# A change to a kernel

A Trainium2 kernel in raw Bass for eight cores. Each change is traced through the code before it is run; then its result is given, and at the end why.

## The inputs

From the reference program:

~~~python
D_MODEL = 1024
BATCH = 1
SEQ = 512
DEPTH = 2
GRID_W = 64
CTX_LEN = 256
N_MIXERS = 4
MIX_CONV = 0
MIX_POOL = 1
MIX_MLA = 2
MIX_CHUNK = 3
BRANCH = D_MODEL
EPS = 1e-6
CONV_WIDTH = 31
POOL_WINDOWS = (2, 4, 8, 16)
POOL_GROUP = BRANCH // len(POOL_WINDOWS)
MLA_HEADS = D_MODEL // 128
MLA_NOPE = 128
MLA_ROPE = 64
MLA_V = 128
MLA_Q_RANK = 3 * D_MODEL // 8
MLA_KV_RANK = D_MODEL // 4
MLA_KVC = MLA_KV_RANK + MLA_ROPE
MLA_SCALE = (MLA_NOPE + MLA_ROPE) ** -0.5
ROPE_THETA = 10000.0
Q_BLOCK = 128
CHUNK = 128
CHUNK_GROUPS = 8
CHUNK_GC = BRANCH // CHUNK_GROUPS
DEPTH_2 = 1
SB_HEADS = 16
SB_HEAD_DIM = 64
SB_WIDTH = SB_HEADS * SB_HEAD_DIM
RET_HEADS = 4
RET_QK_DIM = 256
RET_V_DIM = 2 * RET_QK_DIM
RET_QK_WIDTH = RET_HEADS * RET_QK_DIM
RET_V_WIDTH = RET_HEADS * RET_V_DIM
N_BRANCH = 2
BLOCK = 128
D_FF = -(-8 * D_MODEL // (3 * 256)) * 256
ROPE_BASE = 10000.0
N_MOD = 6
IN_WIDTH = 3 * SB_WIDTH + 2 * RET_QK_WIDTH + 2 * RET_V_WIDTH + N_BRANCH * D_MODEL
def setup_inputs(seed=0):
    out = dict(first_inputs(seed))
    for name, value in second_inputs(seed + 1).items():
        if name != "x":
            out[name + "_2"] = value
    return out
def setup_inputs(seed=0):
    import zlib
    import numpy as np
    out = dict(_drawn_inputs(seed))
    spreads = {}
    factors = {'norm_g': 3.2,
     'b_mod': 5.792,
     'cv_db': 8.0,
     'cv_ln_g': 7.122,
     'cv_ln_b': 8.0,
     'pl_scale': 5.311,
     'g_norm1_2': 13.561,
     'b_branch_2': 62.926,
     'g_norm2_2': 13.07,
     'g_final_2': 8.145}
    for name, (base, spread) in spreads.items():
        noise = np.random.default_rng([zlib.crc32(name.encode()), seed]).standard_normal(out[name].shape)
        drawn = base * np.exp(spread * noise) if base else spread * noise
        out[name] = jnp.asarray(drawn.astype(out[name].dtype))
    for name, factor in factors.items():
        out[name] = (out[name] * factor).astype(out[name].dtype)
    return out
~~~

## The kernel

This version passes the check below. Parts that the changes do not touch are left out, as marked.

~~~python
from contextlib import ExitStack
import numpy as np
import concourse.bass as bass
from concourse import mybir
P = 128
N_CORES = 8
D = 1024
T = 512
OWN = T // N_CORES
KB = D // P
TB = T // P
TILE_W = 256
# ... lines 13 to 25 left out
GROUPS = 4
# ... lines 27 to 35 left out
N_SB = N_POOL_OUT + 4
WIDE = ("sk", "sv", "rk")
STEPS = ("own_h", "late", "late_sum", "late_turn", "pick_h", "split", "scores", "after", "attend", "gain2", "rope", "gates", "ret_scores", "turn_h", "mix_h", "drain", "head_squares",
         "head_norm", "norm2", "final")
def plan():
    items = [("pick_h",), ("sk", 0), ("own_h",), ("sv", 0), ("late_sum", 3), ("sq", 0), ("late_turn", 8), ("split", 2), ("sq", 1), ("br", 0), ("scores", 0), ("late", 2)]
    fill = [("br", 1), ("br", 2), ("br", 3), ("rg", 0), ("rg", 1), ("rg", 2)]
    for g in range(GROUPS - 1):
        items += [("split", 2 * g + 3), ("late", 2), ("sk", g + 1), ("late", 2), ("after", g), fill[2 * g], ("attend", g)]
        items += [("split", 2 * g + 4), ("late", 2), ("sv", g + 1), fill[2 * g + 1], ("late_sum", 4 + g), ("scores", g + 1), ("late_turn", 9 + g)]
        items += [("late", 2)] if g < 2 else []
    items += [("rope",), ("gain2",), ("split", 9), ("rk", 0), ("after", 3), ("rq", 0), ("attend", 3), ("gates", "br")]
    items += [("split", 10), ("rk", 1), ("psb", 0), ("rq", 1), ("rg", 3), ("ret_scores", 0), ("split", 11), ("rk", 2), ("psb", 1)]
    items += [("rk", 3), ("ret_scores", 1), ("ret_scores", 2), ("turn_h", 0), ("ret_scores", 3)] + [("turn_h", q) for q in range(1, 4)]
    items += [("mix_h", q) for q in range(4)]
    items += [("rv", 0), ("gates", "rg"), ("rv", 1), ("head_squares", 0), ("rv", 2), ("head_squares", 1), ("head_norm", 0),
              ("rv", 3), ("head_squares", 2), ("head_norm", 1), ("drain",), ("head_squares", 3), ("head_norm", 2),
              ("pret", 0, 0), ("head_norm", 3), ("pret", 1, 0), ("pret", 0, 1), ("pret", 1, 1), ("drain",)]
    items += [("out", 0), ("out", 1), ("drain",), ("norm2",)]
    items += [("ff", j) for j in range(FFB // 2)]
    items += [("ffo", u, i) for u in range(2) for i in range(3)] + [("drain",), ("final",)]
    return items
PLAN = plan()
TILES = [(item, part) for item in PLAN if item[0] not in STEPS for part in range(1 if item[0] in WIDE else 2)]
N_TILES = N_SB + len(TILES)
TILE_NO = {item: N_SB + i for i, (item, part) in enumerate(TILES) if part == 0}
WIDE_NO = {item: w for w, item in enumerate(i for i in PLAN if i[0] in WIDE)}
WIDE_TILE = [TILE_NO[item] for item in WIDE_NO]
PARTS = {"pret": 2, "ffo": 3}
def unit_of(item):
    return item[:2] if item[0] in PARTS else item
def is_first(item):
    return item[0] not in PARTS or item[2] == 0
def is_last(item):
    return item[0] not in PARTS or item[2] == PARTS[item[0]] - 1
UNIT_NO = {}
for _item in PLAN:
    if _item[0] not in WIDE and _item[0] not in STEPS and is_last(_item):
        UNIT_NO[unit_of(_item)] = len(UNIT_NO)
N_BANKS = 4
UNIT_BANK, UNIT_BEFORE, _in_bank = {}, {}, {}
for _item in PLAN:
    _u = unit_of(_item)
    if _item[0] not in WIDE and _item[0] not in STEPS and is_first(_item):
        _order = sorted(range(N_BANKS if UNIT_NO[_u] >= UNIT_NO[("rv", 0)] else 2), key=lambda i: _in_bank.get(i, -1))
        if _item[0] == "sq":
            _order = [2 + _item[1]]
        UNIT_BANK[_u], UNIT_BEFORE[_u] = _order[0], _in_bank.get(_order[0])
        _in_bank[_order[0]] = UNIT_NO[_u]
OWN_KB = KB // 2
def own_blocks(item, part):
    kb = FFB - 2 * KB if item[0] == "ffo" and is_last(item) else KB
    return min(OWN_KB, kb - OWN_KB * part)
def tile_floats(n):
    if n < N_SB or TILES[n - N_SB][0][0] in WIDE:
        return KB * TILE_W
    return own_blocks(*TILES[n - N_SB]) * 2 * TILE_W
RAW_SLOTS = 17
# ... lines 94 to 104 stand in the diff
def chunk_tile(chunk):
    return 2 + (chunk - N_FIRST) // 4
def raw_slot(n):
    return RAW_SLOT[n]
DMA_LOW = tuple(range(N_CONV + 3, N_CONV + 12))
RAW_USE, RAW_BEFORE = [], []
_uses = {}
for _n in range(N_TILES):
    _slot = raw_slot(_n)
    RAW_BEFORE.append(_uses[_slot][-1] if _slot in _uses else None)
    _uses.setdefault(_slot, []).append(_n)
    RAW_USE.append(len(_uses[_slot]))
MOD_G = 512
N_MOD_GROUPS = 12 * D // MOD_G
MOD_CHUNKS = 4
N_CHUNKS = MOD_CHUNKS * N_MOD_GROUPS
FIRST_GROUPS = 4
N_FIRST = MOD_CHUNKS * FIRST_GROUPS
FIRST_RING = 8
CHUNK_RING = 3
EARLY_RING = 5
MOD_SETS = ((0, 1), (1, 1), (2, 1), (3, 1), (4, 2), (6, 4), (10, 2), (12, 4), (16, 2), (18, 2), (20, 2), (22, 2))
MAX_SET = 4
M_CONV_GATE, M_POOL_NORM, M_POOL_GATE, M_MIX_NORM = (i + 1 for i in range(4, 8))
LATE_GROUP = 10
N_EARLY = MOD_CHUNKS * LATE_GROUP
N_LATE = N_CHUNKS - N_EARLY
def reads_of(g):
    return MOD_CHUNKS * g if g <= LATE_GROUP else N_EARLY + (g - LATE_GROUP) // 2
def set_of(g):
    return max(i for i, (first, _) in enumerate(MOD_SETS) if first <= g)
PAD_C = 31
PAD_W = 2 * PAD_C + 1
COLS = {}
_at = 0
for _name, _n in (("norm_g", 16), ("b_mod", 48), ("b_ada", 48), ("cv_db", 8), ("cv_ln_g", 8),
                  ("cv_ln_b", 8), ("pl_scale", 8), ("g_norm1", 8), ("g_norm2", 8), ("g_final", 8),
                  ("b_branch", 16), ("c", 8), ("c_2", 8), ("dw", 8 * CONV_W)):
    COLS[_name] = _at
    _at += _n
N_COLS = _at
C_MEAN, C_EYE, C_NTRI, C_NONE, C_POOL = (P * i for i in range(5))
C_SEL = C_POOL + 4 * 16
N_CONST = C_SEL + 2 * MAX_SET
O_SEL = 0
O_MASK = O_SEL + N_CORES
O_ROPE = O_MASK + TB * OWN
N_OWN_CONST = O_ROPE + 2 * OWN
def build_program(nc, w_stream, mod_stream, x_in, cols_in, const_in, rope_in, own_in, decay_in, out):
    with ExitStack() as ctx:
# ... lines 155 to 160 left out
        def sem(name):
            return ctx.enter_context(nc.semaphore(name))
        K = 1024
# ... lines 164 to 234 left out
        sbk = blocks(place("sbk", v1, 2 * T, F32), T)
# ... lines 236 to 244 left out
        rk = [blocks(place(f"rk_{i}", v1 + 4 * K * i, 2 * T, F32), T) for i in range(2)]
# ... lines 246 to 259 left out
        ps = ctx.enter_context(nc.psum_tensor("ps", [P, 2, 2, T], F32))
        at_ps = ctx.enter_context(nc.psum_tensor("at_ps", [P, 4, T], F32))
        ps_tok = ps[:, :, :, :].rearrange("p s m (h c) -> p s (m h) c", c=TILE_W)
        own_ps = [ps[:, s, m, 0:TILE_W] for s in (1, 0) for m in range(2)]
# ... lines 264 to 268 left out
        hk_banks = [[at_ps[:, r, :] for r in range(2)] if q == 2 else [ps[:, 0, r, :] for r in range(2)] for q in range(4)]
# ... lines 270 to 307 left out
        kv_first, kv_second, sbq_done = sem("kv_first_half"), sem("kv_second_half"), sem("sbq_done")
        z_done, stick_step, stick_ln = sem("z_done"), sem("stick_step"), sem("stick_ln")
        sp_split, after_done, a_exp = sem("sp_split"), sem("after_done"), sem("a_exp")
# ... lines 311 to 350 left out
            return first_chunk[c % FIRST_RING // 4][:, c % 4]
        def set_ps(n):
            return at_ps[:, 3, TILE_W:TILE_W + 4 * n].rearrange("p (s h i) -> p s h i", s=2, h=2)
        def set_cols(t, first, n):
            if first < FIRST_GROUPS:
                return t[:, 0:16].rearrange("p (h k) -> p k h", h=2)[:, 2 * first:2 * first + 2, :].unsqueeze(3)
            return t[:, 4 * first:4 * (first + n)].rearrange("p (i h s) -> p s h i", h=2, s=2)
        def out_bank(n):
            return 1 - n % 2 if n >= N_POOL_OUT else n % 2
        GRP_OUT = [ps[:, 0, m, :] for m in range(2)] + [at_ps[:, i, :] for i in range(4)] + [ps[:, 1, m, :] for m in range(2)]
        HALF = (slice(0, TILE_W), slice(TILE_W, T))
        def last_out(n, h):
            return [ps[:, out_bank(n), m, 0:TILE_W] if h == 0 else at_ps[:, 1 + m, 0:TILE_W] for m in range(2)]
        def last_stat(n, h):
            return at_ps[:, 0, 0:TILE_W] if h == 0 else ps[:, out_bank(n), 0, TILE_W:T]
        def raw_free(engine, n):
            if n < N_SB:
                split_done(engine, n)
            elif n in WIDE_TILE:
                split_done(engine, N_SB + WIDE_TILE.index(n))
            else:
                engine.wait_ge(tile_done, n + 1)
        slot_opens = {2: (h_lo_ready, 8 * 4), 3: (h_lo_ready, 8 * 5), 4: (h_lo_ready, 8 * 5), 5: (x_picked, N_CORES), 6: (x_picked, N_CORES)}
        slot_opens |= {i: (tile_done, TILE_NO[("rk", 2 + i % 2)] + 1) for i in range(7, 11)}
        slot_opens |= {i: (hk_turned, KB) for i in range(11, 15)}
        slot_opens |= {15: (s_decayed, RET_HEADS), 16: (mix_done, KB // 2)}
        block = ctx.enter_context(nc.Block())
        @block.sync
        def _(sp):
            sp.dma_start(cols[:, :], cols_in).then_inc(cols_in_s, 16)
            sp.dma_start(x_sb[:, 0:2, :], x_in[:, 0:2, :]).then_inc(x_in_s[0], 16)
            sp.dma_start(c_stage[:, :], const_in).then_inc(const_in_s, 16)
            for i in range(1, 4):
                sp.dma_start(x_sb[:, 2 * i:2 * i + 2, :], x_in[:, 2 * i:2 * i + 2, :]).then_inc(x_in_s[i], 16)
            def first_half(n):
                sp.dma_start(raw_at[n][:, 0:1024], w_stream[n, :, 0:1024]).then_inc(first_w_in[n], 16)
            def second_half(n):
                sp.dma_start(raw_at[n][:, 1024:2048], w_stream[n, :, 1024:2048]).then_inc(w_landed[n], 16)
            first_half(0)
            for c in range(N_FIRST):
                if c == 2 * MOD_CHUNKS:
                    first_half(1)
                if c == 3 * MOD_CHUNKS:
                    second_half(0)
                    second_half(1)
                if c >= FIRST_RING:
                    sp.wait_ge(mod_read, c - FIRST_RING + 1)
                sp.dma_start(first_slot(c), mod_stream[c // MOD_CHUNKS, c % MOD_CHUNKS]).then_inc(first_in[c % FIRST_RING], 16)
# ... lines 399 to 405 stand in the diff
                sp.dma_start(raw_at[slot][:, 0:floats], w_stream[n, :, 0:floats]).then_inc(w_landed[slot], 16)
            def load_chunk(c):
                slot = (c - N_FIRST) % EARLY_RING
                if c >= N_FIRST + EARLY_RING:
                    sp.wait_ge(mod_read, c - EARLY_RING + 1)
                else:
                    sp.wait_ge(mods_ready, FIRST_GROUPS)
                sp.dma_start(early_chunk[slot], mod_stream[c // MOD_CHUNKS, c % MOD_CHUNKS]).then_inc(chunk_in[slot], 16)
            load(2)
            load(3)
            for c in range(N_FIRST, N_FIRST + EARLY_RING):
                load_chunk(c)
            for n in range(4, N_TILES):
                load(n)
                for c in range(N_FIRST, N_EARLY - EARLY_RING):
                    if chunk_tile(c) == n - 2:
                        load_chunk(c + EARLY_RING)
        @block.gpsimd
        def _(pool):
            nc.gpsimd.memset(csil[:, :, :], 0.0).then_inc(csil_zeroed, 1)
            nc.gpsimd.memset(one_col[:, :], 0.0).then_inc(one_col_done, 1)
            pool.wait_ge(one_col_done, 1)
            nc.gpsimd.memset(one_col[:, PAD_C:PAD_C + 1], 1.0).then_inc(one_col_done, 1)
            for i, n in enumerate(DMA_LOW):
                pool.wait_ge(w_negated, i + 1)
                pool.dma_start(w_lo[:, n % 2].bitcast(F32), w_raw[:, n % 2], accum_op=ALU.add).then_inc(lo_added[n % 2], 16)
            for c in range(N_EARLY, N_CHUNKS):
                slot = (c - N_FIRST) % CHUNK_RING
                if c >= N_EARLY + CHUNK_RING:
                    pool.wait_ge(late_step, c - CHUNK_RING - N_EARLY + 1)
                else:
                    pool.wait_ge(mod_read, N_EARLY)
                pool.dma_start(mod_chunk[:, slot], mod_stream[c // MOD_CHUNKS, c % MOD_CHUNKS]).then_inc(late_in[slot], 16)
        @block.tensor
        def _(pe):
            def three(out_ap, a_hi, a_lo, b_hi, b_lo, start, stop, inc=None):
                nc.tensor.matmul(out_ap, a_hi, b_hi, start=start, stop=False, skip_group_check=True)
                nc.tensor.matmul(out_ap, a_hi, b_lo, start=False, stop=False, skip_group_check=True)
                last = nc.tensor.matmul(out_ap, a_lo, b_hi, start=False, stop=stop, skip_group_check=True)
                if inc is not None:
                    last.then_inc(inc, 1)
            def split_ready(n):
                high_done(pe, n)
                split_done(pe, n)
            def tile(n, slot, src_hi, src_lo, before_block=None, ks=range(KB), first=True, last=True, finish=True,
                     quarter=None, half_done=None, every=4):
                bank = out_bank(n)
                if n != 2:
                    split_ready(n)
                if before_block is None:
# ... lines 456 to 458 left out
                for i, (m, k) in enumerate(steps):
                    if before_block is not None and m == 0:
                        before_block(k)
                    if quarter is not None and i and i % every == 0:
# ... lines 463 to 465 left out
                    three(ps[:, bank, m, :], w_hi[:, slot, k, c], w_lo[:, slot, k, c], src_hi[:, k, :], src_lo[:, k, :],
                          first and k == ks[0], last and k == ks[-1], inc)
                if quarter is not None:
                    quarter(True)
            def tile_lows_last(n, quarter, src_hi=h_hi, src_lo=h_lo):
                bank, slot = out_bank(n), n % 2
                high_done(pe, n)
                steps = [(m, k) for m in range(2) for k in range(KB)]
                for i, (m, k) in enumerate(steps):
# ... lines 475 to 477 left out
                    for part in (src_hi, src_lo):
                        nc.tensor.matmul(ps[:, bank, m, :], w_hi[:, slot, k, c], part[:, k, :], start=k == 0 and part is src_hi, stop=False,
                                         skip_group_check=True)
                split_done(pe, n)
                for i, (m, k) in enumerate(steps):
# ... lines 483 to 485 left out
                    last = nc.tensor.matmul(ps[:, bank, m, :], w_lo[:, slot, k, c], src_hi[:, k, :], start=False, stop=k == KB - 1,
# ... lines 487 to 514 left out
            def tile_by_halves(u, n, slot, between, m_done, amid=None):
                for h in range(2):
                    if h and amid is not None:
                        amid()
                    for k in range(KB):
                        pe.wait_ge(*((h_lo_ready, 8 * FILL[u] + k + 1) if h else (lo_half, 8 * (u - 2) + k + 1)))
                        for m in range(2):
                            c = slice(P * m, P * m + P)
                            three(ps[:, 0, m, HALF[h]], w_hi[:, slot, k, c], w_lo[:, slot, k, c], h_hi[:, k, HALF[h]], h_lo[:, k, HALF[h]],
# ... lines 524 to 533 left out
            def mod_step(c):
# ... lines 535 to 540 left out
                else:
                    slot, use = (c - N_FIRST) % EARLY_RING, (c - N_FIRST) // EARLY_RING
                    chunk = early_chunk[slot]
                    pe.wait_ge(chunk_in[slot], 16 * use + 16)
# ... lines 545 to 585 left out
            def late_quarters(n, quarter=None):
                count = [0]
                def step(last=False):
                    if quarter is not None:
# ... lines 590 to 623 left out
            def first_block(n, k):
# ... lines 625 to 630 left out
                for m in range(2):
                    c = slice(P * m, P * m + P)
                    three(ps[:, n, m, :], w_hi[:, n, k, c], w_lo[:, n, k, c], h_hi[:, k, :], h_lo[:, k, :], k == 0, k == KB - 1,
# ... lines 634 to 692 left out
            def square_all(last=False):
                if not squared:
                    for k in range(KB):
                        norm_stat(1, k)
                    squared.append(True)
# ... lines 698 to 731 left out
            def own_item(item, src, src0, ready):
                bank, before = UNIT_BANK[unit_of(item)], UNIT_BEFORE[unit_of(item)]
                if item[0] == "sq" and item[1] == 0:
                    pe.wait_ge(kv_first, 1)
                    pe.wait_ge(kv_second, 1)
                elif item == ("br", 0):
                    pe.wait_ge(kv_first, 2)
                    pe.wait_ge(kv_second, 2)
                if is_first(item) and before is not None:
                    pe.wait_ge(y_copied, before + 1)
                for part in range(2):
                    n = TILE_NO[item] + part
                    pe.wait_ge(w_landed[raw_slot(n)], 16 * RAW_USE[n])
                    blocks_here = own_blocks(item, part)
                    for kk in range(blocks_here):
                        k = OWN_KB * part + kk
                        if ready is not None:
# ... lines 749 to 759 left out
            def first_value_highs():
                high_done(pe, N_SB + 1)
                pe.wait_ge(root_ready, 4)
                for tb in range(2):
                    c = slice(P * tb, P * tb + P)
                    for k in range(KB):
                        for part in (h_hi, h_lo):
                            nc.tensor.matmul(ps_tok[:, 1, tb, :], part[:, k, c], w_hi[:, 0, k, :],
                                             start=tb == 0 and k == 0 and part is h_hi, stop=False, skip_group_check=True)
# ... lines 769 to 781 left out
            def wide_tile(item, between):
                kind, i, w = item[0], item[1], WIDE_NO[item]
                split_ready(N_SB + w)
                if kind == "rk" and i:
                    pe.wait_ge(rot_read, i)
                elif w > 1:
                    pe.wait_ge(kv_first, w)
                    pe.wait_ge(kv_second, w)
# ... lines 790 to 793 left out
                if item == ("sv", 0):
                    first_value_rest(between)
                    return
                if item == ("sk", 1):
                    pe.wait_ge(y_copied, UNIT_NO[("sq", 1)] + 1)
                for m, k in [(m, k) for m in range(2) for k in range(KB)]:
                    inc = (tile_done if m else block_done) if k == KB - 1 else None
                    if kind == "sv":
                        continue
                    c = slice(P * m, P * m + P)
                    three(ps[:, 0, m, :], hi[:, k, c], lo[:, k, c], h_hi[:, k, :], h_lo[:, k, :], k == 0, k == KB - 1, inc)
                    if m == 0 and k == KB - 1:
                        between()
                if kind == "sv":
# ... lines 808 to 815 left out
            def scores(g):
                pe.wait_ge(kv_first, 2 * g + 1)
                pe.wait_ge(kv_second, 2 * g + 1)
# ... lines 819 to 821 left out
                for j in range(TB):
                    c = slice(P * j, P * j + P)
                    for p in range(2):
                        nc.tensor.matmul(z_ps[:, j, P * p:P * p + P], sbk[:, p, c], sbq[:, 2 * g + p, :],
# ... lines 826 to 829 left out
            def subtract_after(g):
# ... lines 831 to 836 left out
                last.then_inc(after_done, 1)
            def attend(g):
                pe.wait_ge(a_exp, g + 1)
                pe.wait_ge(kv_first, 2 * g + 2)
                pe.wait_ge(kv_second, 2 * g + 2)
# ... lines 842 to 849 left out
            def ret_scores(h):
                pe.wait_ge(rk_done, 2 * h + 2)
                pe.wait_ge(rq_done, 2 * (h // 2) + 2)
                if h == 0:
                    pe.wait_ge(a_exp, GROUPS)
                elif h >= 2:
                    pe.wait_ge(s_decayed, h - 1)
                for j in range(TB):
                    for c in range(2):
                        k = slice(P * j, P * j + P)
                        last = nc.tensor.matmul(at_ps[:, h % 2, OWN * j:OWN * j + OWN], rk[h % 2][:, c, k], rq[:, h, c, :],
                                                start=j == 0 and c == 0, stop=j == TB - 1 and c == 1, skip_group_check=True)
                last.then_inc(s_done, 1)
            def turn_h(q):
# ... lines 864 to 871 left out
                for r in range(2):
                    bank = hk_banks[q][r]
                    for i in range(4):
                        tb, c = 2 * r + i // 2, i % 2
                        for part in (h_hi, h_lo):
                            last = nc.tensor.matmul(bank[:, P * i:P * i + P], part[:, 2 * q + c, P * tb:P * tb + P], eye_r[:, :],
                                                    start=i == 0 and part is h_hi, stop=i == 3 and part is h_lo, skip_group_check=True)
                    last.then_inc(hk_turned, 1)
            def mix_h(q):
                pe.wait_ge(hk_first, q + 1)
                pe.wait_ge(hk_second, q + 1)
                if q == 0:
                    pe.wait_ge(s_decayed, RET_HEADS)
                    pe.wait_ge(o_copied, 2 * GROUPS)
# ... lines 886 to 915 left out
            def own_source(kind, item):
                if kind in ("sq", "br", "rq", "rg"):
                    return h_own, 0, (h_own_ready, 1)
                if kind == "psb":
                    return osb, 0, (o_copied, 2 * GROUPS)
# ... lines 921 to 930 left out
            def flush():
                if pending is not None:
                    turn(pending)
            for item in PLAN:
# ... lines 935 to 938 left out
                elif kind not in STEPS:
                    src, src0, ready = own_source(kind, item)
                    if ready is not None:
# ... lines 942 to 970 left out
        def _(act):
            def split(n, slot):
                act.wait_ge(w_landed[slot], (n - slot) * 8 + 16)
                if n in DMA_LOW:
                    nc.scalar.activation(w_lo[:, slot], w_raw[:, slot], ACT.Copy, scale=-1.0).then_inc(w_negated, 1)
                nc.scalar.activation(w_hi[:, slot], w_raw[:, slot], ACT.Copy).then_inc(w_hi_done, 1)
            def done(n):
                act.wait_ge(tile_done, n + 1)
            def squares(u, k, src, dst=None, inc=sq_ready):
# ... lines 980 to 985 left out
                nc.scalar.activation(sq[:, k % SQ_RING, :] if dst is None else dst, src, ACT.Square).then_inc(inc, 1)
# ... lines 987 to 994 left out
            def norm_hi(u, n_free, ks=range(KB)):
                r, part = SHIFT[u]
                idx = NORM_NO[u]
                if n_free:
                    done(n_free - 1)
# ... lines 1000 to 1004 left out
            def update_steps(n0, u):
                for j in range(3):
                    done(n0 + j)
# ... lines 1008 to 1013 left out
            def norm_by_halves(n, u):
# ... lines 1015 to 1041 left out
                done(n)
# ... lines 1043 to 1045 left out
            def copy_set(i):
# ... lines 1047 to 1049 left out
                nc.scalar.activation(mod_copy[:, :], at_ps[:, 3, 0:TILE_W], ACT.Copy).then_inc(mod_copied, 1)
            def take_set(i):
                first, n = MOD_SETS[i]
                act.wait_ge(mod_summed, i + 1)
                nc.scalar.activation(set_cols(mods, first, n), set_ps(n), ACT.Copy).then_inc(mods_ready, 1)
# ... lines 1055 to 1064 left out
            def first_hi(n):
                act.wait_ge(first_w_in[n], 16)
                nc.scalar.activation(w_hi[:, n, 0:4], w_raw[:, n, 0:4], ACT.Copy).then_inc(first_w_hi, 1)
            def second_hi(n):
                act.wait_ge(w_landed[n], 16)
                nc.scalar.activation(w_hi[:, n, 4:8], w_raw[:, n, 4:8], ACT.Copy).then_inc(w_hi_done, 1)
# ... lines 1071 to 1084 left out
            for j in range(4):
                n = N_CONV + 2 * j
                done(n)
                if j:
                    act.wait_ge(y_ready, 2 * j)
                else:
                    act.wait_ge(w_landed[0], 32)
                    nc.scalar.activation(w_hi[:, 0, 0:4], w_raw[:, 0, 0:4], ACT.Copy).then_inc(first_w_hi, 1)
                    act.wait_ge(h_lo_ready, 8)
                nc.scalar.activation(sa[:, 0:2, :], ps[:, n % 2], ACT.Copy).then_inc(a_copied, 1)
                if j:
                    split(n + 2, n % 2)
                else:
                    nc.scalar.activation(w_hi[:, 0, 4:8], w_raw[:, 0, 4:8], ACT.Copy).then_inc(w_hi_done, 1)
                done(n + 1)
                nc.scalar.activation(sa[:, 2:4, :], ps[:, (n + 1) % 2], ACT.Sigmoid).then_inc(sig_ready, 1)
# ... lines 1101 to 1108 left out
                for m in range(2):
                    for i in range(PE_TAPS[j]):
                        c = COLS["dw"] + CONV_W * (2 * j + m) + CONV_W - PE_TAPS[j] + i
                        last = nc.scalar.activation(diag[:, diag_at[j % 2] + PE_TAPS[j] * m + i, :],
                                                    eye_r[:, :].bitcast(F32), ACT.Copy, scale=cols[:, c:c + 1])
# ... lines 1114 to 1118 left out
            def gate(j):
                n = N_CONV + 8 + j
                done(n)
                nc.scalar.activation(gs_sb[:, 2 * j:2 * j + 2, :], ps[:, n % 2], ACT.Silu).then_inc(gs_ready, 1)
# ... lines 1123 to 1134 left out
            for k in range(KB):
                if k + 1 < KB:
                    ln_activate(k + 1)
                act.wait_ge(ln_y, k + 1)
                nc.scalar.activation(g_hi[:, k, :], y_sb[:, k, :], ACT.Copy).then_inc(h_hi_ready, 1)
                if k == 3:
                    gate(3)
            update_steps(N_CONV_OUT, 2)
            act.wait_ge(pads_done, 2)
            for j in range(4):
                n = N_POOL + j
                done(n)
                if j:
                    act.wait_ge(g_lo_ready, 2 * j)
                nc.scalar.activation(vpad[:, :, POOL_PAD:POOL_PAD + T], ps[:, n % 2], ACT.Copy).then_inc(v_copied, 1)
                split(n + 2, n % 2)
                for m in range(2):
                    act.wait_ge(pooled, 2 * j + m + 1)
                    nc.scalar.activation(g_hi[:, 2 * j + m, :], pool_b[:, m, 0:T], ACT.Copy).then_inc(g_hi_ready, 1)
                if j == 0:
                    copy_set(6)
                elif j == 2:
                    take_set(6)
            for j in range(4):
                n = N_POOL + 4 + j
                done(n)
                if j == 3:
                    copy_set(7)
                nc.scalar.activation(gs_sb[:, 2 * j:2 * j + 2, :], ps[:, n % 2], ACT.Silu).then_inc(gs_ready, 1)
                split(n + 2, n % 2)
                if j == 3:
                    take_set(7)
            for k in range(KB):
                act.wait_ge(grp_y, k + 1)
                nc.scalar.activation(h_hi[:, k, :], sa[:, k % 4, :], ACT.Copy).then_inc(h_hi_ready, 1)
            done(N_GRP)
            split(N_GRP + 2, N_GRP % 2)
            update_steps(N_POOL_OUT, 3)
            def wide_split(w):
                n = WIDE_TILE[w]
                done(WIDE_TILE[w - 2])
                act.wait_ge(w_landed[raw_slot(n)], 16 * RAW_USE[n])
                nc.scalar.activation(w_hi[:, (w + 1) % 2], raw_wide[raw_slot(n)], ACT.Copy).then_inc(w_hi_done, 1)
            def wide_first(item):
                kind, i, w = item[0], item[1], WIDE_NO[item]
                if kind == "rk":
                    return
                act.wait_ge(block_done, w + 1)
                if i:
# ... lines 1184 to 1189 stand in the diff
                u = UNIT_NO[unit_of(item)]
                if u >= 2:
                    act.wait_ge(y_turned, u - 1)
                nc.scalar.activation(y_copy[:, u % 2, :], own_ps[UNIT_BANK[unit_of(item)]], ACT.Copy).then_inc(y_copied, 1)
            def own_rest(item):
                kind, i, u = item[0], item[1], UNIT_NO[unit_of(item)]
                if kind == "ff":
                    act.wait_ge(y_turned, u + 1)
                    if i:
                        act.wait_ge(y_taken, u)
                    nc.scalar.activation(f_silu[:, :, :], turn_ps.rearrange("p (c s) t -> p c s t", s=2)[:, :, 0, :],
                                         ACT.Silu).then_inc(f_silu_done, 1)
                elif kind in ("out", "ffo"):
                    act.wait_ge(x_new, (0 if kind == "out" else 2) + i + 1)
                    nc.scalar.activation(t_own[:, 4 * i:4 * i + 4, :], x_own[:, 4 * i:4 * i + 4, :], ACT.Square).then_inc(xo_sq, 1)
                    if kind == "ffo" and i == 0:
                        log_table()
            def softplus_log(g):
                act.wait_ge(z_done, g + 1)
                if g:
                    act.wait_ge(o_done, g)
                nc.scalar.activation(z_tmp[:, :], z_flat, ACT.Abs).then_inc(stick_step, 1)
                act.wait_ge(stick_step, 2 * g + 1)
                nc.scalar.activation(z_tmp[:, :], z_tmp[:, :], ACT.Exp, scale=-1.0).then_inc(stick_step, 1)
                act.wait_ge(stick_step, 2 * g + 2)
                nc.scalar.activation(z_tmp[:, :], z_tmp[:, :], ACT.Ln, bias=1.0).then_inc(stick_ln, 1)
            def attended(g):
                act.wait_ge(o_done, g + 1)
                for half in range(2):
                    r = slice(64 * half, 64 * half + 64)
                    nc.scalar.activation(osb[r, 2 * g:2 * g + 2, :], o_ps[r, :, r], ACT.Copy).then_inc(o_copied, 1)
            def inverse_own(src, dst, scale, stat, count, root, rs_sem):
                act.wait_ge(stat, count)
                nc.scalar.activation(dst, src, ACT.Ln, scale=scale, bias=eps_c[:, 0:1]).then_inc(root, 1)
                act.wait_ge(root, count)
                nc.scalar.activation(dst, dst, ACT.Exp, scale=-0.5).then_inc(rs_sem, 1)
            pending = later = None
            for item in PLAN:
                kind = item[0]
                if kind in WIDE:
                    if pending is not None:
                        own_rest(pending)
                    wide_first(item)
                    pending = None
                    if later is not None:
                        attended(later)
                        later = None
                elif kind not in STEPS:
                    done(TILE_NO[item] + 1)
                    if is_last(item):
                        copy_out(item)
                    if pending is not None:
                        own_rest(pending)
                    pending = item if is_last(item) else None
                    if later is not None:
                        attended(later)
# ... lines 1246 to 1251 stand in the diff
                    elif kind == "late_turn":
                        take_set(item[1])
                    elif kind == "scores":
                        softplus_log(item[1])
                    elif kind == "after":
                        act.wait_ge(after_done, item[1] + 1)
                        nc.scalar.activation(z_tmp[:, :], z_flat, ACT.Exp).then_inc(a_exp, 1)
                    elif kind == "attend":
                        later = item[1]
                    elif kind == "rope":
                        act.wait_ge(mods_ready, len(MOD_SETS))
                        act.dma_start(rope, rope_in).then_inc(rope_in_s, 16)
                        act.dma_start(decay, decay_in).then_inc(decay_in_s, 16)
                    elif kind == "turn_h":
                        q = item[1]
                        act.wait_ge(hk_turned, 2 * q + 1)
                        nc.scalar.activation(hk[q][:, 0:2, :].rearrange("p j d -> p (j d)"), hk_banks[q][0],
                                             ACT.Copy).then_inc(hk_first, 1)
                    elif kind == "mix_h":
                        q = item[1]
                        act.wait_ge(mix_done, q + 1)
                        nc.scalar.activation(mix[:, 2 * q:2 * q + 2, :, :], mix_bank(q).rearrange("p (k h t) -> p k h t", k=2, t=OWN),
                                             ACT.Copy).then_inc(mix_copied, 1)
                    elif kind == "gates" and item[1] == "br":
                        act.wait_ge(y_taken, UNIT_NO[("br", 3)] + 1)
                        nc.scalar.activation(gates[:, :, :], gates[:, :, :], ACT.Sigmoid).then_inc(gates_done, 1)
                    elif kind == "gates":
                        act.wait_ge(y_taken, UNIT_NO[("rg", 3)] + 1)
                        nc.scalar.activation(rg[:, :, :], rg[:, :, :], ACT.Silu).then_inc(gates_done, 1)
                        log_table()
                    elif kind == "head_squares":
                        h = item[1]
                        act.wait_ge(y_taken, UNIT_NO[("rv", h)] + 1)
                        if h:
                            act.wait_ge(head_stat, h)
                        nc.scalar.activation(head_sq[:, :, :], o_raw[:, 4 * h:4 * h + 4, :], ACT.Square).then_inc(head_sq_done, 1)
                    elif kind == "head_norm":
                        h = item[1]
                        if h:
                            act.wait_ge(ret_gated, h)
                        inverse_own(at_ps[:, h % 2, 0:OWN], rs_head[:, :], 2.0, head_stat, h + 1, head_root, head_rs)
                    elif kind in ("norm2", "final"):
                        i = ("norm2", "final").index(kind)
                        inverse_own(at_ps[:, 2, 0:OWN], rs_own[:, :], 1.0, xo_stat, i + 1, xo_root, xo_rs)
                        if i == 0:
                            nc.scalar.preload_act_table_set("silu_and_others")
                        else:
# ... lines 1299 to 1301 left out
                    elif kind == "drain" and pending is not None:
# ... lines 1303 to 1305 left out
        def _(dve):
            def split(n, slot):
                assert n not in DMA_LOW
                dve.wait_ge(w_hi_done, n + 1)
                nc.vector.tensor_tensor(w_lo[:, slot], w_raw[:, slot], w_hi[:, slot].bitcast(F32), ALU.subtract).then_inc(w_lo_done, 1)
            def done(n):
                dve.wait_ge(tile_done, n + 1)
            def low(dst, src, hi, inc, scale=None):
                if scale is None:
# ... lines 1315 to 1343 left out
            def add_squares(u, j):
                before = 5 * (u - 2)
                for k in (2 * j, 2 * j + 1):
                    dve.wait_ge(sq_ready, 8 * u + k + 1)
                    if k == 0:
                        continue
# ... lines 1350 to 1372 left out
            def update_steps(n0, u, gate, x0, late_ops):
                r, part = GATE[gate]
                dve.wait_ge(mods_ready, {"conv": M_CONV_GATE, "pool": M_POOL_GATE}[gate])
                for j in range(3):
# ... lines 1377 to 1379 left out
                    for m in range(2):
                        done(n)
                        k = 2 * j + m
                        c = mod_col(r, part, k)
                        nc.vector.scalar_tensor_tensor(x_sb[:, k, :], ps[:, out_bank(n), m, :], mods[:, c:c + 1], x_sb[:, k, :],
# ... lines 1385 to 1480 left out
            for j in range(4):
# ... lines 1482 to 1486 left out
                done(n + 1)
# ... lines 1488 to 1503 left out
            done(N_CONV_OUT - 2)
# ... lines 1505 to 1533 left out
            for j in range(4):
                n = N_POOL + j
                win = 2 << j
                done(n)
# ... lines 1538 to 1547 left out
                assert src is pool_a
# ... lines 1549 to 1570 left out
            for j in range(4):
                n = N_POOL + 4 + j
                done(n)
# ... lines 1574 to 1577 left out
            def group_y(k):
                if k == 7:
                    done(N_GRP)
# ... lines 1581 to 1591 left out
            done(N_GRP - 1)
# ... lines 1593 to 1598 left out
            step = [0]
            def mark(op):
                op.then_inc(own_step, 1)
                step[0] += 1
            def settle():
                dve.wait_ge(own_step, step[0])
            dve.wait_ge(own_in_s, 16)
            mark(nc.vector.tensor_copy(mask_r[:, :, :], own_const[:, O_MASK:O_MASK + TB * OWN].rearrange("p (j t) -> p j t", t=OWN)))
            mark(nc.vector.memset(sbq[:, :, :], 0.0))
            settle()
            def pick_x():
                for c in range(N_CORES):
                    src, sel = x_sb[:, :, OWN * c:OWN * c + OWN], own_const[:, O_SEL + c:O_SEL + c + 1]
                    if c == 0:
                        nc.vector.tensor_scalar(x_own[:, :, :], src, sel, None, ALU.mult).then_inc(x_picked, 1)
                    else:
                        dve.wait_ge(x_picked, c)
                        nc.vector.scalar_tensor_tensor(x_own[:, :, :], src, sel, x_own[:, :, :], ALU.mult, ALU.add).then_inc(x_picked, 1)
            def own_h():
                for c in range(N_CORES):
                    src, sel = rs[:, OWN * c:OWN * c + OWN], own_const[:, O_SEL + c:O_SEL + c + 1]
                    if c == 0:
                        nc.vector.tensor_scalar(rs_own[:, :], src, sel, None, ALU.mult).then_inc(rs_picked, 1)
                    else:
                        dve.wait_ge(rs_picked, c)
                        nc.vector.scalar_tensor_tensor(rs_own[:, :], src, sel, rs_own[:, :], ALU.mult, ALU.add).then_inc(rs_picked, 1)
                dve.wait_ge(x_picked, N_CORES)
                mark(nc.vector.tensor_tensor(x_gain[:, :, :], x_own[:, :, :], along(gp[:, :], OWN), ALU.mult))
                dve.wait_ge(rs_picked, N_CORES)
                settle()
                mark(nc.vector.tensor_tensor(t_own[:, :, :], x_gain[:, :, :], over(rs_own[:, :], KB), ALU.mult))
                settle()
                c = mod_col(SHIFT[3][0], SHIFT[3][1], 0)
                nc.vector.tensor_tensor(h_own[:, :, :], t_own[:, :, :], along(mods[:, c:c + KB], OWN), ALU.add).then_inc(h_own_ready, 1)
            update_steps(N_POOL_OUT, 3, "pool", 8, (3, 3, 0))
            dve.wait_ge(x_updated, 2 * KB)
            def wide_split(w):
                slot = raw_slot(WIDE_TILE[w])
                dve.wait_ge(w_hi_done, N_SB + w + 1)
                nc.vector.tensor_tensor(w_lo[:, (w + 1) % 2], raw_wide[slot], w_hi[:, (w + 1) % 2].bitcast(F32),
                                        ALU.subtract).then_inc(w_lo_done, 1)
            def own_shift(shift_col):
                halves = [slice(KB // 2 * i, KB // 2 * i + KB // 2) for i in range(2)]
                for i, ks in enumerate(halves):
                    mark(nc.vector.tensor_tensor(t_own[:, ks, :], x_gain[:, ks, :], over(rs_own[:, :], KB // 2), ALU.mult))
                settle()
                for i, ks in enumerate(halves):
# ... lines 1646 to 1651 stand in the diff
                        dve.wait_ge(rope_in_s, 16)
                    a, b, cos, sin = ps[:, 0, 0, :], ps[:, 0, 1, :], rope[:, 0, :], rope[:, 1, :]
                    mark(nc.vector.tensor_tensor(rt[:, 0, :], a, cos, ALU.mult))
                    mark(nc.vector.tensor_tensor(rt[:, 2, :], b, sin, ALU.mult))
                    mark(nc.vector.tensor_tensor(rt[:, 1, :], a, sin, ALU.mult))
                    nc.vector.tensor_tensor(rt[:, 3, :], b, cos, ALU.mult).then_inc(rot_read, 1)
                    settle()
                    dve.wait_ge(*((z_done, GROUPS), (o_done, GROUPS), (s_done, 1), (s_done, 2))[i])
                    nc.vector.tensor_tensor(rk[i % 2][:, 0, :], rt[:, 0, :], rt[:, 2, :], ALU.subtract).then_inc(rk_done, 1)
                    dve.wait_ge(rot_read, i + 1)
                    nc.vector.tensor_tensor(rk[i % 2][:, 1, :], rt[:, 1, :], rt[:, 3, :], ALU.add).then_inc(rk_done, 1)
                    dve.wait_ge(rk_done, 2 * i + 2)
                    return
                if i:
                    dve.wait_ge(z_done if kind == "sk" else o_done, i)
                if kind == "sk":
                    nc.vector.tensor_copy(sbk[:, 1, :], ps[:, 0, 1, :]).then_inc(kv_second, 1)
                else:
                    nc.vector.tensor_copy(sbv[:, 2:4, :], ps_tok[:, 0 if i else 1, 2:4, :]).then_inc(kv_second, 1)
            def update_own(u, i, gate):
                c = mod_col(gate[0], gate[1], 4 * i)
                bs = slice(4 * i, 4 * i + 4)
                nc.vector.tensor_tensor(y_sum[:, u % 2], turn_ps, along(mods[:, c:c + 4], OWN), ALU.mult).then_inc(y_taken, 1)
                dve.wait_ge(y_taken, u + 1)
                nc.vector.tensor_tensor(x_own[:, bs, :], x_own[:, bs, :], y_sum[:, u % 2], ALU.add).then_inc(x_new, 1)
                dve.wait_ge(x_new, (0 if gate == GATE_OUT else 2) + i + 1)
                g = COLS["g_final"] + 4 * i
                gain_col = gp2[:, bs] if gate == GATE_OUT else cols[:, g:g + 4]
                mark(nc.vector.tensor_tensor(x_gain[:, bs, :], x_own[:, bs, :], along(gain_col, OWN), ALU.mult))
            def take(item):
                kind, i, u = item[0], item[1], UNIT_NO[unit_of(item)]
                turned = turn_ps
                bs = slice(4 * i, 4 * i + 4)
                dve.wait_ge(y_turned, u + 1)
                if kind == "br":
                    c = COLS["b_branch"] + 4 * i
                    nc.vector.tensor_tensor(gates[:, bs, :], turned, along(cols[:, c:c + 4], OWN), ALU.add).then_inc(y_taken, 1)
                elif kind == "rg":
                    nc.vector.tensor_copy(rg[:, bs, :], turned).then_inc(y_taken, 1)
                elif kind == "rv":
                    nc.vector.tensor_copy(o_raw[:, bs, :], turned).then_inc(y_taken, 1)
                elif kind == "sq":
                    for half in range(2):
                        r = slice(64 * half, 64 * half + 64)
                        nc.vector.tensor_scalar(sbq[r, bs, r], turned[r], SB_SCALE, None, ALU.mult).then_inc((sbq_done, y_taken)[half], 1)
                elif kind == "rq":
                    for s in range(2):
# ... lines 1699 to 1705 left out
                elif kind == "psb":
# ... lines 1707 to 1734 left out
            for item in PLAN:
                kind = item[0]
                if kind in WIDE:
                    if pending is not None:
# ... lines 1739 to 1741 left out
                elif kind not in STEPS:
                    if pending is not None:
                        take(pending)
                    pending = item if is_last(item) else None
                else:
# ... lines 1747 to 1783 left out
                    elif kind == "drain" and pending is not None:
# ... lines 1785 to 1793 left out
def _shape_constants():
# ... lines 1795 to 1815 left out
    for c in range(N_CORES):
# ... lines 1817 to 1821 left out
        own.append(np.ascontiguousarray(np.concatenate([sel, mask, (f(RK_SCALE) * rope[:, :, mine]).reshape(P, -1)], axis=1)))
        d = np.where(diff >= 0, np.exp(np.maximum(diff, 0)[None] * log_gamma[:, None, None]), 0).astype(f)
        decay.append(np.ascontiguousarray(d.reshape(RET_HEADS, TB, P, OWN).transpose(2, 0, 1, 3)))
    return const, rope, own, decay
def kernel(**inputs):
# ... lines 1827 to 1841 left out
    by_kind = {kind: w_in[:, p:q] for kind, p, q in zip(("sq", "sk", "sv", "rq", "rk", "rv", "rg", "br"), cuts[:-1], cuts[1:])}
    by_kind |= {"psb": a["w_proj_sb_2"][0], "out": a["w_out_2"][0], "pret": a["w_proj_ret_2"][0], "ffo": a["w_ffn_out_2"][0]}
    wide_tiles = {kind: _weight_tiles(by_kind[kind]) for kind in WIDE}
    for item, part in TILES:
        kind, j = item[:2]
        if kind in WIDE:
            tiles.append(wide_tiles[kind][j].reshape(P, -1))
            continue
# ... lines 1850 to 1859 left out
        tiles.append(tile.reshape(P, -1))
# ... lines 1861 to 1887 left out
~~~

## The check

Each version is built for the chip and then run in the instruction-level simulator with its race detector on. The run must end, and the outputs must be finite and agree with the reference within bounds. A version can fail by a data race, a semaphore race, a deadlock, NaN or inf, wrong values, a read of memory that it has not written, or a refusal by the build. The simulator fills memory that was never written with NaN and refuses most reads of bytes that still belong to an earlier tile.

## Change 1, to the kernel above

~~~diff
--- before.py
+++ after.py
@@ -94,11 +94,16 @@
 FIRST_SLOTS = (2, 1, 3, 4, 0, 5, 6)
 def after_tile(item):
     return TILE_NO[item] + (0 if item[0] in WIDE else 1)
-SLOT_OPENS = {after_tile(("rk", 2)) + 8: (8, 10), after_tile(("rk", 3)) + 10: (7, 9), after_tile(("rk", 3)) + 12: (15, 11, 12, 13, 14),
-              after_tile(("rk", 3)) + 17: (16,)}
+SLOT_OPENS = {after_tile(("rk", 2)) + 9: (8, 10), after_tile(("rk", 3)) + 11: (7, 9), after_tile(("rk", 3)) + 13: (15, 11, 12, 13, 14),
+              after_tile(("rk", 3)) + 18: (16,)}
+LENT_TILE = TILE_NO[("psb", 1)]
+LENT_SLOT = 16
 RAW_SLOT = [n % 2 for n in range(N_SB + 2)]
 _order = list(FIRST_SLOTS)
 for _n in range(N_SB + 2, N_TILES):
+    if _n == LENT_TILE:
+        RAW_SLOT.append(LENT_SLOT)
+        continue
     _order = list(SLOT_OPENS.get(_n, ())) + _order
     RAW_SLOT.append(_order[0])
     _order = _order[1:] + _order[:1]
@@ -399,7 +404,11 @@
             sp.dma_start(own_const[:, :], own_in).then_inc(own_in_s, 16)
             def load(n):
                 slot, floats = raw_slot(n), tile_floats(n)
-                if RAW_BEFORE[n] is not None:
+                if n == LENT_TILE:
+                    sp.wait_ge(after_done, GROUPS)
+                elif RAW_BEFORE[n] == LENT_TILE:
+                    sp.wait_ge(*slot_opens[slot])
+                elif RAW_BEFORE[n] is not None:
                     raw_free(sp, RAW_BEFORE[n])
                 else:
                     sp.wait_ge(*slot_opens[slot])
@@ -1184,6 +1193,9 @@
                     act.wait_ge(z_done if kind == "sk" else o_done, i)
                 if kind == "sk":
                     nc.scalar.activation(sbk[:, 0, :], ps[:, 0, 0, :], ACT.Copy).then_inc(kv_first, 1)
+                    if i == 0:
+                        done(WIDE_TILE[w])
+                        nc.scalar.activation(sbk[:, 1, :], ps[:, 0, 1, :], ACT.Copy).then_inc(kv_second, 1)
                 else:
                     nc.scalar.activation(sbv[:, 0:2, :], ps_tok[:, 0 if i else 1, 0:2, :], ACT.Copy).then_inc(kv_first, 1)
             def copy_out(item):
@@ -1246,6 +1258,9 @@
                         later = None
                 else:
                     if kind == "split":
+                        if item[1] == 10 and later is not None:
+                            attended(later)
+                            later = None
                         wide_split(item[1])
                     elif kind == "late_sum":
                         copy_set(set_of(LATE_GROUP + 2 * item[1]))
@@ -1646,6 +1661,8 @@
                     nc.vector.tensor_tensor(h_own[:, ks, :], t_own[:, ks, :], along(shift_col[:, ks], OWN), ALU.add).then_inc(h_ffn_ready, 1)
             def wide_second(item):
                 kind, i, w = item[0], item[1], WIDE_NO[item]
+                if item == ("sk", 0):
+                    return
                 done(WIDE_TILE[w])
                 if kind == "rk":
                     if i == 0:
~~~

### Trace

1. Hunks, in order.
 - Slot plan: the `SLOT_OPENS` keys move up by one (8, 10, 12, 17 become 9, 11, 13, 18). `LENT_TILE` is part 0 of ("psb", 1), placed in raw slot 16 outside the rotation.
 - `load(n)`: the lent tile waits `after_done >= 4`; the next tenant of slot 16 waits `slot_opens[16]`.
 - ACT `wide_first`: for ("sk", 0) ACT also waits `done(WIDE_TILE[0])`, copies `ps[:, 0, 1, :]` to `sbk[:, 1, :]` and increments `kv_second`.
 - ACT loop: at ("split", 10) the pending `attended(3)` is issued before the split.
 - DVE `wide_second`: returns at once for ("sk", 0), so its copy and its `kv_second` increment are gone.

2. Slot rotation. Counted from N_SB + 2, the tiles are sq0 0-1, sq1 2-3, br0 4-5, sk1 6, br1 7-8, sv1 9, br2 10-11, sk2 12, br3 13-14, sv2 15, rg0 16-17, sk3 18, rg1 19-20, sv3 21, rg2 22-23, rk0 24, rq0 25-26, rk1 27, psb0 28-29, rq1 30-31, rg3 32-33, rk2 34, psb1 35-36, rk3 37. With (2,1,3,4,0,5,6), index 34 takes slot 6 and index 35 is lent to slot 16. Index 36 takes slot 2 (before: 1) and index 37 takes slot 1 (before: 3). Does rk3 in slot 1 have a wide view? sv2 at index 15 already used slot 1 through `raw_wide[raw_slot(n)]`, so that view exists. Every tile after the lent one moves one rotation step back, which the +1 on each key matches.

3. Counts on slot 16. `_uses[16]` is [LENT_TILE, later tile], so `RAW_USE` is 1 and then 2, and the readers wait 16 and then 32 on `w_landed[16]`. The second load waits `mix_done >= 4`. PE reaches that only after psb 1, where it waited for 16 itself. Two DMAs are therefore never in flight on that semaphore. The tile has 4*2*256 = 2048 floats.

4. Can the lent load deadlock? SP stops at `sp.wait_ge(after_done, GROUPS)` with every earlier tile already issued. `subtract_after(3)` stands after ("rk", 0) in `PLAN`, ahead of psb 1, and needs only earlier tiles. No cycle. The later openings wait for `tile_done` of rk2/rk3, `hk_turned`, `s_decayed` and `mix_done`; those need tiles up to rk3, and the first opening is at rk2 + 9 = rk3 + 6. No cycle there either.

5. Are slot 16's bytes free between `after_done = 4` and psb 1? The placement lines are left out. If the later occupant is an `hk` block, its copy waits `hk_turned`, which PE raises after the psb 1 matmuls. If it were filled after `ret_scores(0)`, it would overlap, since that step precedes psb 1. The printed lines do not decide this; it stays a residual risk.

6. `attended(3)` before `wide_split(10)`. It waits `o_done >= 4`. PE's `attend(3)` needs `a_exp >= 4`, which ACT issued at ("after", 3), and `kv_first`/`kv_second >= 8`, which come from sv3 earlier. `wide_split(10)` itself waits for rk0 only. `later` is then None, so the copy is not repeated at rk1, and `o_copied` still ends at 8. This closes.

7. The ACT copy for ("sk", 0). Is the operand legal? ACT reads fp32 PSUM and writes SBUF, which is allowed. Does it see finished data? `done(WIDE_TILE[0])` waits for the tile_done that PE raises on m = 1, k = 7. Does PE need ACT meanwhile? PE calls `between()` within the tile. ACT's first copy waits only for `block_done`, and the second wait is met without a later ACT instruction visible in print. No deadlock appears.

8. Who increments `kv_second` now? The first printed increment is ACT's for w = 0. The next is DVE's for w = 1: `done(WIDE_TILE[w])`, then `if i:` is skipped because i = 0, then `nc.vector.tensor_copy(sbv[:, 2:4, :], ...).then_inc(kv_second, 1)`. Before the change both were DVE instructions in one FIFO, so value 1 meant sk 0. Is there still an order between them?

9. A path is needed from ACT's sk 0 copy to PE's sv 0 completion, since DVE waits only for that. PE in sv 0: `split_ready(N_SB + 1)` concerns highs and lows made before the item loop, because explicit splits begin at 2. `elif w > 1` is false for w = 1, so no `kv_first`/`kv_second` wait is made. `first_value_highs` waits `root_ready >= 4` from the earlier norm. sv 0 writes `ps_tok[:, 1, ...]`, not slot 0, so it has no bank reason to wait for the sk copy. Lines 769-781, which include the body around `first_value_rest`, are left out; no printed line orders the two. DVE's own work between is `own_h`, whose printed waits are `x_picked`, `rs_picked` and `own_step`, all raised by DVE.

10. Who waits? At ("sq", 0), `pe.wait_ge(kv_first, 1)` and `pe.wait_ge(kv_second, 1)`. `kv_first >= 1` is met by ACT's first copy, issued before the new one. `kv_second >= 1` can be met by ACT's sk 0 copy or by DVE's sv 0 copy. Two engines raise the semaphore without order, so the wait no longer names one event.

11. Consequence for data. sq 0 uses bank 2, which is `ps[:, 0, 0, 0:256]`. sq 1 uses bank 3, which is `ps[:, 0, 1, 0:256]`, the bank that the new ACT copy reads. For sq 1, `before` is None and there is no kv wait; its protection was the >= 1 wait at sq 0. With DVE's increment counted, PE may pass without knowledge of ACT's read, unless left-out lines wait in between. The value side is safe: br 0 waits `kv_second >= 2`, needing both, before `scores(0)` reads `sbk[:, 1]`. In a timed run ACT's short copy normally ends far before the long sv 0 tile does, so numbers would come out right.

12. Later values. For sk 1, PE waits both counters at 2, and DVE raises 3 only after that tile, so from there on the order is restored. The fault is confined to the first two increments.

13. Weighing. The slot lending and the moved `attended` trace clean except for unseen placement. The split of `kv_second` between ACT and DVE leaves `kv_second >= 1` at sq 0 open to either increment, a property of the dependency graph on every schedule. A race detector should report that before any bank overlap at sq 1. The doubt is a wait hidden in `first_value_rest`. The forecast is a semaphore race on `kv_second`.

Verdict before the run: it fails with a semaphore race (chance of passing: 24 in 100).

### Result

The version failed with a semaphore race.

~~~text
SemaphoreRace: PE (I-2902) waits for semaphore $209 kv_second_half >= 1, which can be met by Activation (I-5457) (incremented it to 1) and also by DVE (I-6904) (incremented it to 2): on hardware the wait may pass after either.
~~~

## Trying a fix

Steps 8 to 10 found it: PE (I-2902) is the `kv_second >= 1` wait at ("sq", 0), Activation (I-5457) the moved sk 0 copy, and DVE (I-6904) the sv 0 copy. DVE's increment must follow ACT's, so the wait belongs before DVE's sv 0 copy.

~~~diff
--- before.py
+++ after.py
@@ -1682,4 +1682,6 @@
                 if i:
                     dve.wait_ge(z_done if kind == "sk" else o_done, i)
+                else:
+                    dve.wait_ge(kv_second, 1)
                 if kind == "sk":
                     nc.vector.tensor_copy(sbk[:, 1, :], ps[:, 0, 1, :]).then_inc(kv_second, 1)
~~~

Only ("sv", 0) reaches the new branch. DVE raises `kv_second` to 2 after ACT raised it to 1, so PE's wait names ACT's copy, and bank 3 is read before sq 1 writes it. ACT needs only the sk 0 tile for that increment, so no cycle appears. No count changes. The remaining risks are the left-out placement of slot 16 and a race over the bytes of `sbk[:, 1, :]`, now written by ACT; both seem smaller than the chance of a clean run. Chance of passing: 80 in 100.

The patched version passed the check.

The run confirms that the counter is the whole fault in the simulator; on a chip the patched version was not run. It cures the race: DVE's sv 0 copy loses its possible overlap with ACT's sk 0 copy. "DVE's increment must follow ACT's" is too strong, since a wait at ("sq", 0) that needs both increments would also be safe. The printed code offers such a place, which was not run: a wait for `kv_second >= 2` at ("sq", 0) would need both increments, and the third comes only after the later sk 1 tile. The slot loan and the moved `attended` were not tested alone.

## Why change 1 failed

The deciding rule, from the message, is that unordered increments may not both be able to meet one wait value. Before the change DVE's in-order queue kept them in order.

For a chip (not run) the printed code leaves harm open: ("sq", 1) matmuls could collide with ACT's read, by the Trainium skill's page on PSUM, unless left-out lines order them. The `br` wait for 2 still protects `sbk`.

The trace in hindsight. The forecast was right, by the true cause. Steps 8 to 10 decided it. Step 3 is false: "`_uses[16]` is [LENT_TILE, later tile]". Counted from N_SB + 2, with FFB = 22 taken from D_FF = 2816, the ring of 17 gives slot 16 the tiles 35, 55, 72 and 89, so `RAW_USE` runs 1 to 4; the first two loads take the two new branches, and the third and fourth wait through `raw_free`. Step 6 is false: "waits for rk0 only"; `wide_split(10)` also waits for `w_landed`. Neither touches the fault. Steps 5, 9 and 11 rested on left-out lines. The message settles step 9: nothing hidden ordered the increments. The patched version keeps the slot loan and passed, so step 5's doubt shows no fault in the simulator. No second fault was named.

To carry over. When one of a series of increments moves to another engine, check for each wait value whether the engine making the next increment can get there first, with nothing ordering its increment after the moved one or after the wait itself.
